# A change to a kernel

A Trainium2 kernel in raw Bass. Each change is traced through the code before it is run; then its result is given, and at the end why.

## The inputs

From the reference program:

~~~python
D_MODEL = 1024
BATCH = 1
SEQ = 256
DEPTH = 2
DEC_BATCH = 8
DEC_SEQ = 4
PAST_LEN = 2048
PAGE_SIZE = 128
SSD_HEAD_DIM = 64
SSD_INNER = D_MODEL
SSD_HEADS = SSD_INNER // SSD_HEAD_DIM
SSD_GROUPS = 2
SSD_HPG = SSD_HEADS // SSD_GROUPS
SSD_STATE = 128
SSD_CONV = 4
SSD_CHUNK = 128
SSD_CONV_DIM = SSD_INNER + 2 * SSD_GROUPS * SSD_STATE
SSD_IN = SSD_INNER + SSD_CONV_DIM + SSD_HEADS
RWKV_HEAD_DIM = 64
RWKV_DIM = D_MODEL
RWKV_HEADS = RWKV_DIM // RWKV_HEAD_DIM
RWKV_DECAY_LORA = 64
RWKV_A_LORA = 64
RWKV_GATE_LORA = 128
RWKV_IN = 3 * RWKV_DIM + RWKV_DECAY_LORA + RWKV_A_LORA + RWKV_GATE_LORA
RWKV_LN_EPS = 64e-5
MLA_HEADS = 8
MLA_NOPE = 128
MLA_ROPE = 64
MLA_QK = MLA_NOPE + MLA_ROPE
MLA_V = 128
MLA_Q_RANK = 512
MLA_KV_RANK = 256
MLA_IN = MLA_Q_RANK + MLA_KV_RANK + MLA_ROPE
MLA_OUT = MLA_HEADS * MLA_V
ROPE_BASE = 10000.0
Q_BLOCK = 128
IN_DIM = SSD_IN + RWKV_IN + MLA_IN
N_BRANCH = 3
D_FF = 2816
FFN_CONV = 3
NORM_EPS = 1e-6
~~~

The reference program's inputs, by name, type and shape:

~~~text
x_prompt: float32 [1, 256, 1024]
x_sample: float32 [8, 4, 1024]
cache_kv_latent: float32 [2, 160, 128, 256]
cache_k_rope: float32 [2, 160, 128, 64]
page_table: int32 [8, 16]
state_ssm: float32 [2, 8, 16, 64, 128]
state_ssm_conv: float32 [2, 8, 3, 1536]
state_rwkv: float32 [2, 8, 16, 64, 64]
state_rwkv_shift: float32 [2, 8, 3328]
state_ffn_conv: float32 [2, 8, 2, 5632]
norm_mix_g: float32 [2, 1024]
w_in: float32 [2, 1024, 6736]
ssd_conv_w: float32 [2, 4, 1536]
ssd_conv_b: float32 [2, 1536]
ssd_dt_bias: float32 [2, 16]
ssd_a_log: float32 [2, 16]
ssd_d: float32 [2, 16]
ssd_norm_g: float32 [2, 1024]
rwkv_shift_mu: float32 [2, 3328]
rwkv_w0: float32 [2, 1024]
rwkv_w_up: float32 [2, 64, 1024]
rwkv_a0: float32 [2, 1024]
rwkv_a_up: float32 [2, 64, 1024]
rwkv_g_up: float32 [2, 128, 1024]
rwkv_k_k: float32 [2, 1024]
rwkv_k_a: float32 [2, 1024]
rwkv_r_k: float32 [2, 16, 64]
rwkv_ln_g: float32 [2, 1024]
rwkv_ln_b: float32 [2, 1024]
mla_q_a_g: float32 [2, 512]
mla_w_q_b: float32 [2, 512, 8, 192]
mla_kv_a_g: float32 [2, 256]
mla_w_kb: float32 [2, 256, 8, 128]
mla_w_vb: float32 [2, 256, 8, 128]
mla_q_norm_g: float32 [2, 192]
mla_k_norm_g: float32 [2, 192]
w_gate: float32 [2, 1024, 3072]
b_gate: float32 [2, 3072]
w_o_ssd: float32 [2, 1024, 1024]
w_o_rwkv: float32 [2, 1024, 1024]
w_o_mla: float32 [2, 1024, 1024]
w_out: float32 [2, 1024, 1024]
norm_ffn_g: float32 [2, 1024]
ffn_w_up: float32 [2, 1024, 5632]
ffn_conv_w: float32 [2, 3, 5632]
ffn_conv_b: float32 [2, 5632]
ffn_w_down: float32 [2, 2816, 1024]
~~~

## The kernel

This version passes the check below. Parts that the changes do not touch are left out, as marked.

~~~python
from contextlib import ExitStack
import numpy as np
import concourse.bass as bass
from concourse import mybir
F32 = mybir.dt.float32
I32 = mybir.dt.int32
F32R = mybir.dt.float32r
ALU = mybir.AluOpType
ACT = mybir.ActivationFunctionType
AX = mybir.AxisListType
ds = bass.ds
P = 128
D = 1024
DT = D // P
SEQ = 256
DEPTH = 2
NB = 8
NS = 4
NSAM = NB * NS
T = SEQ + NSAM
# ... lines 21 to 28 left out
RT = RWKV_IN // P
HEADS, NOPE, ROPE, QRANK, KVRANK = 8, 128, 64, 512, 256
QK = NOPE + ROPE
D_FF = 2816
FT = D_FF // P
# ... lines 34 to 39 left out
RING = 3
BANK = 512
# ... lines 42 to 50 left out
PCOL = {}
# ... lines 52 to 66 left out
def const_array():
# ... lines 68 to 93 left out
    inv = np.float32(10000.0) ** (-np.arange(32, dtype=np.float32) / np.float32(32))
    cos, sin = np.zeros((P, 96), np.float32), np.zeros((P, 96), np.float32)
    for n, (first, rows) in enumerate(TOK):
# ... lines 97 to 111 left out
    def __init__(self, eng, sem, base=0):
        self.eng, self.sem, self.base, self.n = eng, sem, base, 0
# ... lines 114 to 120 left out
    def col(self, name, j=0, n=None, rows=P):
        at, width = CCOL[name]
        return self.const[0:rows, at + j:at + (width if n is None else j + n)]
# ... lines 124 to 126 left out
    def ldram(self, name):
        a = self.d[name]
        names = "abcdefg"[:len(a.shape) - 1]
        s = a[ds(self.layer, 1)]
        sp = " ".join(names)
        first = f"(l {names[0]})" if names else "l"
        return s.rearrange(f"l {sp} -> {first} {' '.join(names[1:])}")
class Stage:
# ... lines 135 to 143 left out
    def sem(self, name):
        s = self.nc.alloc_semaphore(name + self.tag)
        self.sems.append(s)
        return s
    def sb(self, name, shape, dt=F32):
        return self.ctx.enter_context(self.nc.sbuf_tensor(name + self.tag, shape, dt))
    def ps(self, name, shape, dt=F32):
        return self.ctx.enter_context(self.nc.psum_tensor(name + self.tag, shape, dt))
    def adopt(self, sems):
        self.sems += sems
# ... lines 154 to 171 left out
def load_x(nc, k):
    with Stage(nc) as st:
        x_tm = st.sb("x_tm", [P, 3, D])
        banks = st.ps("x_banks", [P, 8, BANK])
        loaded, transposed, copied = st.sem("x_loaded"), st.sem("x_transposed"), st.sem("x_copied")
# ... lines 177 to 204 left out
def round_unit(nc, act, ring, heads, loaded, multiplied, rounded, turn, slot, first, per=16, tiles=DT * 2):
    act.wait_ge(loaded[slot], (turn + 1) * per)
    if not first:
        act.wait_ge(multiplied, (turn - 1) * RING + (slot + 1))
    nc.scalar.copy(heads[:, slot, 0:tiles * P], ring[:, slot, 0:tiles * P]).then_inc(rounded, 1)
def rest_unit(ops, eng, ring, heads, rests, rounded, split, turn, slot, tiles=DT * 2):
    eng.wait_ge(rounded, turn * RING + (slot + 1))
    ops.tensor_tensor(rests[:, slot, 0:tiles * P], ring[:, slot, 0:tiles * P],
                            heads[:, slot, 0:tiles * P].bitcast(F32), ALU.subtract).then_inc(split, 1)
def product(nc, out, wh, wl, xh, xl, start, stop):
    nc.tensor.matmul(out, wh, xh, start=start, stop=False)
    nc.tensor.matmul(out, wh, xl, start=False, stop=False)
    return nc.tensor.matmul(out, wl, xh, start=False, stop=stop)
# ... lines 218 to 232 left out
def mla_project(nc, k):
    w = k.ldram("w_in")
    with Stage(nc) as st:
        ring, ring0 = st.sb("mla_w", [P, 3, DT, 256]), st.sb("mla_w_first_rest", [P, 6, 256])
        heads, rests = st.sb("mla_w_heads", [P, 2, DT, 256], F32R), st.sb("mla_w_rests", [P, 2, DT, 256], F32R)
        sq = st.sb("mla_sq", [P, 6, T])
        inv = k.latent_inverse
# ... lines 240 to 246 left out
        banks = st.ps("mla_banks", [P, 8, BANK])
        loaded = [st.sem(f"weights_loaded{i}") for i in range(4)]
# ... lines 249 to 253 left out
        rounded, split, kv_in = st.sem("weights_rounded"), st.sem("weights_split"), st.sem("w_kb_w_vb_loaded")
        made, kept, squared = st.sem("products_made"), st.sem("products_kept"), st.sem("squared")
        summed, inverse, scaled = st.sem("summed"), st.sem("inverse_root"), st.sem("scaled")
# ... lines 257 to 306 left out
                        last = nc.tensor.matmul(banks[:, n, 0:T], k.col("ones"), sq[:, t, :], start=t == t0, stop=t == t1 - 1)
# ... lines 308 to 400 left out
def mla_qkv(nc, k):
    with Stage(nc) as st:
# ... lines 403 to 408 left out
        sq = k.sq
        banks = st.ps("qkv_banks", [P, 8, BANK])
        loaded, step, gathered = st.sem("weights_loaded"), st.sem("dve_step"), st.sem("pages_gathered")
        k_made, v_made, q_made, q_kept, k_kept, v_kept = (st.sem(n) for n in ("k_rows_made", "v_rows_made", "q_rows_made", "q_kept", "k_kept", "v_kept"))
        gain_made, gain_kept = st.sem("gain_made"), st.sem("gain_T_kept")
        k_whole, q_rope, k_squared, q_squared, k_summed, q_summed, inverse, q_normed, k_normed = (st.sem(n) for n in (
            "k_rope_joined", "q_rotated", "k_squared", "q_squared", "k_summed", "q_summed", "inverse_root", "q_normed", "k_normed"))
# ... lines 416 to 430 left out
        with st.block() as block:
# ... lines 432 to 521 left out
            def _(act):
# ... lines 523 to 541 left out
                def norm_queries(n):
# ... lines 543 to 551 left out
                    one = ss[:, n, :, :]
# ... lines 553 to 634 left out
        banks = st.ps("attn_banks", [P, 8, BANK])
# ... lines 636 to 787 left out
def mla_absorb(nc, k):
    with Stage(nc) as st:
        kbT = st.sb("w_kb_T", [P, HEADS, KVRANK])
        sq = st.sb("new_key_sq", [NSAM, HEADS * NOPE])
# ... lines 792 to 794 left out
        banks = st.ps("absorb_banks", [P, 8, BANK])
        turned, t_kept, made, qa_kept = st.sem("kb_turned"), st.sem("kb_T_kept"), st.sem("qa_made"), st.sem("qa_kept")
        new_made, squared, summed, inverse, step = (st.sem(n) for n in ("new_keys_made", "new_squared", "new_summed", "new_inverse", "dve_step"))
        w_heads = st.sem("weight_heads_ready")
# ... lines 799 to 882 left out
def rwkv_sample_pool(nc, k, pool, step):
    c = Chain(pool, step)
    R, W, K, V, KK, KKA = range(6)
# ... lines 886 to 909 left out
def cache_attention(nc, k):
# ... lines 911 to 922 left out
    with Stage(nc) as st:
# ... lines 924 to 938 left out
        top, inv, diag = (reuse(1600 + 32 * n, 1, 32)[:, 0, :] for n in range(3))
        diag = diag[0:32, :]
        kpe_sq = k.samT[:, 0:2, :, :].rearrange("p a b c -> p (a b c)").rearrange("p (j c) -> p j c", c=ROPE)
        sq = st.sb("key_sq", [P, 2, KW + 32])
# ... lines 943 to 955 left out
        turned, headed, t_kept, keyed, scored, squared, summed, taken = (st.sem(n) for n in (
            "page_turned", "page_head_ready", "page_T_ready", "page_keys_made", "page_scored", "page_squared", "page_summed", "page_scores_kept"))
        rope_sq, rope_sum, tot, inverse = (st.sem(n) for n in ("rope_squared", "rope_summed", "sumsq_total", "inverse_root"))
        scaled, topped, top_turned, peaked, spread, shifted, exped = (st.sem(n) for n in (
# ... lines 960 to 979 left out
        with st.block() as block:
# ... lines 981 to 1024 left out
            def _(pe):
# ... lines 1026 to 1046 left out
                def finish(b, slot, at):
# ... lines 1048 to 1056 left out
                        nc.tensor.matmul(mbank[:, 288:320], k.const[0:32, CCOL["ones"][0]:CCOL["ones"][0] + P], diag[:, :],
                                         start=True, stop=True, skip_group_check=True).then_inc(spread, 1)
                    if at in VALUES:
# ... lines 1060 to 1063 left out
                        for j in range(*VALUES[at]):
                            g = j % 4
                            c = lat[:, slot, j, :] if j < PAGES else new_c1[:, :]
                            last = nc.tensor.matmul(mbank[32 * g:32 * g + 32, 0:LW], s[:, slot, j, :], c, start=j < 4, stop=j + 4 >= J,
                                                    skip_group_check=True)
# ... lines 1069 to 1216 left out
def ssd_project(nc, k):
    G, NZ, NX, NU = 2, 4, 6, 10
    ORDER = [NZ, NZ + 1, 0, NZ + 2, NZ + 3, 1, NZ + 4, NZ + 5, 2, 3, NU]
    AT = [ORDER.index(NZ + x) for x in range(NX)]
    W = 3 + SEQ + NB * (3 + NS)
    w = k.ldram("w_in")
    with Stage(nc) as st:
        ring = st.sb("w_ring", [P, RING, DT * G * P])
        heads, rests = st.sb("w_heads", [P, RING, DT * G * P], F32R), st.sb("w_rests", [P, RING, DT * G * P], F32R)
        raw = st.sb("xbc_padded", [P, RING, G, W])
# ... lines 1227 to 1232 left out
        v_ready, inverse, normed, y_out, y_back, y_turned = (st.sem(n) for n in (
            "var_ready", "inverse_root", "y_normed", "y_stored", "y_back", "y_turned"))
        banks = st.ps("ssd_banks", [P, 8, BANK])
        loaded = [st.sem(f"weights_loaded{r}") for r in range(RING)]
        piece_in = [st.sem(f"first_piece_loaded{q}") for q in range(3)]
        piece_rounded, piece_split = st.sem("first_pieces_rounded"), st.sem("first_pieces_split")
        rounded, split = st.sem("weights_rounded"), st.sem("weights_split")
        def piece(buf, q):
            return buf[:, 0, 2 * q * G * P:2 * (q + 1) * G * P]
        made, freed, step = (st.sem(n) for n in ("unit_made", "unit_evacuated", "dve_step"))
# ... lines 1243 to 1248 left out
        with st.block() as block:
# ... lines 1250 to 1270 left out
            def _(pe):
# ... lines 1272 to 1305 left out
                pe.wait_ge(split, NU + 1)
# ... lines 1307 to 1312 left out
            def _(act):
# ... lines 1314 to 1319 left out
                def heads_of(u):
                    round_unit(nc, act, ring, heads, loaded, made, rounded, u // RING, u % RING, u < RING)
# ... lines 1322 to 1324 left out
                act.wait_ge(loaded[0], 16)
                nc.scalar.copy(piece(heads, 3), piece(ring, 3)).then_inc(rounded, 1)
                act.wait_ge(v_ready, 1)
                nc.scalar.activation(stat2[:, :], stat2[:, :], ACT.Ln, bias=k.col("rwkv_eps"), scale=1.0 / 64).then_inc(inverse, 1)
                act.wait_ge(inverse, 1)
                nc.scalar.activation(stat2[:, :], stat2[:, :], ACT.Exp, scale=-0.5).then_inc(inverse, 1)
# ... lines 1331 to 1355 left out
            def _(dve):
# ... lines 1357 to 1364 left out
                for q in range(3):
                    dve.wait_ge(piece_rounded, q + 1)
                    nc.vector.tensor_tensor(piece(rests, q), piece(ring, q), piece(heads, q).bitcast(F32), ALU.subtract).then_inc(piece_split, 1)
                dve.wait_ge(rounded, 1)
                nc.vector.tensor_tensor(piece(rests, 3), piece(ring, 3), piece(heads, 3).bitcast(F32), ALU.subtract).then_inc(split, 1)
# ... lines 1370 to 1372 left out
                nc.vector.tensor_copy(k.o_mla[:, :, SEQ:T], banks[:, 6, 0:HEADS * NSAM].rearrange("p (h c) -> p h c", h=HEADS)).then_inc(v_kept, 1)
                rest_unit(nc.vector, dve, ring, heads, rests, rounded, split, 0, 1)
                def keep_last(x):
                    r, t0 = x % RING, 2 * x
                    c(nc.vector.tensor_copy(sample[:, r, :, :, 0:3], k.sconv_T[:, t0:t0 + 2, :].rearrange("p g (b j) -> p g b j", j=3)))
                    dve.wait_ge(freed, AT[x] + 1)
                    nc.vector.tensor_copy(last_T[:, t0:t0 + 2, 0:3], raw[:, r, :, SEQ:SEQ + 3]).then_inc(kept, 1)
                    nc.vector.tensor_copy(last_T[:, t0:t0 + 2, 3:27].rearrange("p g (b j) -> p g b j", j=3), sample[:, r, :, :, NS:NS + 3]).then_inc(kept, 1)
                def convolve(x):
                    r, t0 = x % RING, 2 * x
# ... lines 1383 to 1396 left out
                for x in range(NX):
                    for u in range(max(2, 2 * x + 1), min(2 * x + 3, NU + 1)):
                        rest_unit(nc.vector, dve, ring, heads, rests, rounded, split, u // RING, u % RING)
                    if x == 3:
                        dve.wait_ge(y_turned, 1)
                        for t in range(DT):
                            last = nc.vector.tensor_scalar(k.o_rwkv[:, t, SEQ:T], banks[:, 7, t * NSAM:(t + 1) * NSAM],
                                                           k.par("rwkv_ln_g", t), k.par("rwkv_ln_b", t), ALU.mult, ALU.add)
                        c(last)
                        c(nc.vector.tensor_tensor(k.o_rwkv[:, :, SEQ:T], k.o_rwkv[:, :, SEQ:T], k.sam_bonus[:, :, :], ALU.add))
                        nc.vector.tensor_tensor(k.o_rwkv[:, :, SEQ:T], k.o_rwkv[:, :, SEQ:T], k.sam_gate[:, :, :], ALU.mult)
# ... lines 1408 to 1410 left out
                        keep_last(x + 1)
                    convolve(x)
def merge(nc, k):
    N = 3 * DT
# ... lines 1415 to 1425 stand in the diff
        made, gated, joined, step = (st.sem(n) for n in ("unit_made", "gate_ready", "unit_joined", "dve_step"))
        branches = (("w_o_rwkv", k.o_rwkv, 1), ("w_o_mla", k.o_mla, 2), ("w_o_ssd", k.yT, 0))
        sq, inv = merged, gate
        squared, summed, inverse, y_ready = (st.sem(n) for n in ("squared", "squares_summed", "inverse_root", "ssd_normed"))
# ... lines 1430 to 1437 left out
        with st.block() as block:
            @block.sync
            def _(sp):
                for u in range(NU):
                    r = u % RING
                    if u >= RING:
                        sp.wait_ge(split, u - RING + 1)
                    for g in range(2):
                        if u < N:
                            br, d = u // DT, u % DT
                            src = wg[:, gate_tile(u) * P:(gate_tile(u) + 1) * P] if g == 0 else k.ldram(branches[br][0])[:, d * P:(d + 1) * P]
                        else:
                            d = 2 * (u - N) + g
                            src = k.ldram("w_out")[:, d * P:(d + 1) * P]
                        if u == 0:
                            for half in range(2):
                                q = 2 * g + half
                                sp.dma_start(piece(ring, q).rearrange("p (t n) -> p t n", n=P),
                                             src[half * HALF:(half + 1) * HALF].rearrange("(t p) n -> p t n", p=P)).then_inc(loaded[0] if g else piece_in[q], 16)
# ... lines 1457 to 1464 stand in the diff
                        last = nc.tensor.matmul(banks[:, 6 + g, 0:T], k.col("ones"), sq[:, 4 * g + t, :], start=t == 0, stop=t == 3)
                    last.then_inc(summed, 1)
                for u in range(NU):
                    r, br = u % RING, u // DT
                    if u == 3:
                        pe.wait_ge(inverse, 2)
                    if u:
                        pe.wait_ge(split, u + 1)
                    if u >= 4:
                        pe.wait_ge(joined, u - 3)
                    for g in range(2):
                        if u == 0 and g == 1:
                            pe.wait_ge(split, 1)
                        if g == 0 and u < N:
                            xh, xl = k.hh, k.hl
                        else:
                            if u % DT == 0:
                                pe.wait_ge(out_split, br + 1 if br < 3 else 3 + DT)
                            xh, xl = oh[:, br % 2, :, :], ol[:, br % 2, :, :]
                        for t in range(DT):
                            if u == 0 and g == 0 and t % 4 == 0:
                                pe.wait_ge(piece_split, t // 4 + 1)
                            c = slice((g * DT + t) * P, (g * DT + t + 1) * P)
# ... lines 1488 to 1493 stand in the diff
                    if u < NU:
                        round_unit(nc, act, ring, heads, loaded, made, rounded, u // RING, u % RING, u < RING, per=32)
                for g in range(2):
                    nc.scalar.activation(sq[:, 4 * g:4 * g + 4, :], k.yT[:, 4 * g:4 * g + 4, :], ACT.Square).then_inc(squared, 1)
# ... lines 1498 to 1500 left out
                act.wait_ge(loaded[0], 32)
                nc.scalar.copy(heads[:, 0, 2 * HALF:4 * HALF], ring[:, 0, 2 * HALF:4 * HALF]).then_inc(rounded, 1)
                nc.scalar.copy(oh[:, 0, :, :], branches[0][1][:, :, :]).then_inc(out_rounded, 1)
                heads_of(1)
                for g in range(2):
                    act.wait_ge(summed, g + 1)
                    nc.scalar.activation(inv[:, g, :], banks[:, 6 + g, 0:T], ACT.Ln, bias=k.col("eps"), scale=1.0 / 512).then_inc(inverse, 1)
                act.wait_ge(inverse, 2)
                nc.scalar.activation(inv[:, :, :], inv[:, :, :], ACT.Exp, scale=-0.5).then_inc(inverse, 1)
                for u in range(N):
# ... lines 1511 to 1516 left out
                    heads_of(u + 2)
# ... lines 1518 to 1520 left out
                    if u >= 2:
                        act.wait_ge(joined, u - 1)
                    nc.scalar.activation(gate[:, u % 2, :], banks[:, 2 * (u % 4), 0:T], ACT.Sigmoid, bias=k.par("b_gate", gate_tile(u))).then_inc(gated, 1)
                    if u >= 2 * DT + 1:
                        act.wait_ge(joined, u)
                        nc.scalar.copy(oh[:, 1, u - 1 - 2 * DT, :], merged[:, u - 1 - 2 * DT, :]).then_inc(out_rounded, 1)
                act.wait_ge(joined, N)
# ... lines 1528 to 1533 stand in the diff
                def rests_of(u):
                    if u < NU:
                        rest_unit(nc.vector, dve, ring, heads, rests, rounded, split, u // RING, u % RING)
                def merged_rest(d):
                    dve.wait_ge(out_rounded, 3 + d + 1)
                    nc.vector.tensor_tensor(ol[:, 1, d, :], merged[:, d, :], oh[:, 1, d, :].bitcast(F32), ALU.subtract).then_inc(out_split, 1)
                for q in range(2):
                    dve.wait_ge(piece_rounded, q + 1)
                    nc.vector.tensor_tensor(piece(rests, q), piece(ring, q), piece(heads, q).bitcast(F32), ALU.subtract).then_inc(piece_split, 1)
                dve.wait_ge(rounded, 1)
                nc.vector.tensor_tensor(rests[:, 0, 2 * HALF:4 * HALF], ring[:, 0, 2 * HALF:4 * HALF],
                                        heads[:, 0, 2 * HALF:4 * HALF].bitcast(F32), ALU.subtract).then_inc(split, 1)
                dve.wait_ge(out_rounded, 1)
                nc.vector.tensor_tensor(ol[:, 0, :, :], branches[0][1][:, :, :], oh[:, 0, :, :].bitcast(F32), ALU.subtract).then_inc(out_split, 1)
                rests_of(1)
# ... lines 1549 to 1552 left out
                for u in range(N):
                    d = u % DT
                    if u in SPLIT_AT:
                        br = SPLIT_AT[u]
                        dve.wait_ge(out_rounded, br + 1)
                        nc.vector.tensor_tensor(ol[:, br % 2, :, :], branches[br][1][:, :, :], oh[:, br % 2, :, :].bitcast(F32), ALU.subtract).then_inc(out_split, 1)
                    rests_of(u + 2)
# ... lines 1560 to 1563 left out
                    if u < DT:
                        nc.vector.tensor_tensor(merged[:, d, :], ps, gate[:, u % 2, :], ALU.mult).then_inc(joined, 1)
                    else:
                        c(nc.vector.tensor_tensor(term[:, :], ps, gate[:, u % 2, :], ALU.mult))
                        nc.vector.tensor_tensor(merged[:, d, :], merged[:, d, :], term[:, :], ALU.add).then_inc(joined, 1)
                        dve.wait_ge(joined, u + 1)
                for d in (DT - 2, DT - 1):
# ... lines 1571 to 1605 stand in the diff
        last2 = last_T[:, :, :].rearrange("p (g t) c -> p g t c", g=2)
        state2 = k.fconv_T[:, :, :].rearrange("p (g t) c -> p g t c", g=2)
        def down(u):
            return ((0, 0), (1, 0), (0, 1), (1, 1))[u - FT] if u < FT + 4 else ((u - FT) // 2, (u - FT) % 2)
        with st.block() as block:
# ... lines 1611 to 1632 stand in the diff
                        pe.wait_ge(freed, (i - 1) * RING + r + 1)
                    for g in range(2):
                        for t in range(DT):
# ... lines 1636 to 1643 stand in the diff
                    r, (d, half) = u % RING, down(u)
                    if d == 0:
                        pe.wait_ge(act_split, FT if half else HT)
                    pe.wait_ge(split, u + 1)
                    if d >= 2 and half == 0:
# ... lines 1649 to 1655 stand in the diff
                        q = u - FT - 1
                        pe.wait_ge(freed, FT)
                        if q >= 6:
                            pe.wait_ge(rows_kept, q - 5)
                        for i in range(4):
# ... lines 1661 to 1663 left out
            def _(act):
                def silu(u, r):
                    act.wait_ge(convolved, u + 1)
                    nc.scalar.activation(gate[:, r, 0:W - 2], acc[:, r, 0, 0:W - 2], ACT.Silu).then_inc(silu_done, 1)
                def round_product(u, r):
# ... lines 1669 to 1679 stand in the diff
                    if isinstance(i, int) and u + 2 >= FT:
                        heads_of(*ahead(i, r), tiles=HT)
                    else:
                        heads_of(*ahead(i, r))
# ... lines 1684 to 1687 left out
                    nc.scalar.copy(raw[:, r, :, 2:2 + SEQ], src[:, :, 0:SEQ])
# ... lines 1689 to 1699 left out
                for u in range(FT, FT + ND):
                    if u + 2 < FT + ND:
                        heads_of((u + 2) // RING, (u + 2) % RING, False, tiles=HT)
                    q = u - FT - 1
                    if 0 <= q < 11:
# ... lines 1705 to 1709 left out
                        c = slice(q * BANK, (q + 1) * BANK)
                        act.dma_start(k.ldram("p_ffn_conv").rearrange("o j c -> (o j) c")[:, c], rows[0:2, q % 3, :]).then_inc(stored[q % 3], 16)
                        act.dma_start(k.ldram("s_ffn_conv").rearrange("b j c -> (b j) c")[:, c], rows[2:2 + 2 * NB, q % 3, :]).then_inc(stored[q % 3], 16)
                for r in range(3):
                    act.wait_ge(stored[r], 32 * len(range(r, 11, 3)))
            @block.vector
            def _(dve):
# ... lines 1717 to 1731 stand in the diff
                rests_of(0, 1)
                PER = 3
                def product_rest(u, r):
                    dve.wait_ge(act_rounded, u + 1)
                    one = (slice(None), ds(u, 1), slice(None))
                    nc.vector.tensor_tensor(al[one].rearrange("p o t -> p (o t)"), prod[:, r, :],
                                            ah[one].bitcast(F32).rearrange("p o t -> p (o t)"), ALU.subtract).then_inc(act_split, 1)
                def finish(u, r):
                    dve.wait_ge(silu_done, u + 1)
                    nc.vector.tensor_tensor(prod[:, r, 0:SEQ], gate[:, r, 0:SEQ], acc[:, r, 1, 0:SEQ], ALU.mult)
                    nc.vector.tensor_tensor(prod[:, r, SEQ:T].rearrange("p (b s) -> p b s", s=NS), gate_s[:, r, :, 0:NS],
                                            acc_s[:, r, 1, :, 0:NS], ALU.mult).then_inc(unit_done, 1)
                def unit(i, r, first):
                    u = i * RING + r
                    if isinstance(i, int) and u + 2 >= FT:
                        rests_of(*ahead(i, r)[0:2], tiles=HT)
# ... lines 1748 to 1756 left out
                    for j in range(3):
                        for g in range(2):
                            at = PCOL["ffn_conv_w01"][0] + j * 2 * FT if j < 2 else PCOL["ffn_conv_w2"][0]
                            tap = k.params[:, ds(u + (at + g * FT), 1)]
                            bias = k.params[:, ds(u + (PCOL["ffn_conv_b"][0] + g * FT), 1)]
# ... lines 1762 to 1776 left out
                dve.wait_ge(act_split, FT - 3)
# ... lines 1778 to 1780 left out
                for u in range(FT, FT + ND):
# ... lines 1782 to 1784 left out
                    if half:
                        dve.wait_ge(made, u + 1)
                        nc.vector.tensor_tensor(k.xT[:, d, :], banks[:, 6 + d % 2, 0:T], k.xT[:, d, :], ALU.add).then_inc(added, 1)
# ... lines 1788 to 1790 left out
        banks = st.ps("x_banks", [P, 6, BANK])
# ... lines 1792 to 1810 left out
def norm_squares(nc, src, sq, squared):
    for d in range(DT):
        nc.scalar.activation(sq[:, d, :], src[:, d, :], ACT.Square).then_inc(squared, 1)
def norm_sum(nc, k, pe, total, sq, squared, summed):
    for d in range(DT):
        pe.wait_ge(squared, d + 1)
        last = nc.tensor.matmul(total, k.col("ones"), sq[:, d, :], start=d == 0, stop=d == DT - 1, skip_group_check=True)
    last.then_inc(summed, 1)
def norm_inverse(nc, k, act, total, inv, summed, inverse):
    act.wait_ge(summed, 1)
    nc.scalar.activation(inv, total, ACT.Ln, bias=k.col("eps"), scale=1.0 / D).then_inc(inverse, 1)
    act.wait_ge(inverse, 1)
    nc.scalar.activation(inv, inv, ACT.Exp, scale=-0.5).then_inc(inverse, 1)
def norm_scale(nc, k, dve, src, gain, sq, inv, inverse, scaled):
    dve.wait_ge(inverse, 2)
    for d in range(DT):
        nc.vector.scalar_tensor_tensor(sq[:, d, :], src[:, d, :], k.par(gain, d), inv, ALU.mult, ALU.mult).then_inc(scaled, 1)
def norm_heads(nc, act, sq, heads, scaled, headed):
    for d in range(DT):
        act.wait_ge(scaled, d + 1)
        nc.scalar.copy(heads[:, d, :], sq[:, d, :]).then_inc(headed, 1)
def norm_rests(nc, dve, sq, heads, rests, headed, rested):
    for d in range(DT):
        dve.wait_ge(headed, d + 1)
        nc.vector.tensor_tensor(rests[:, d, :], sq[:, d, :], heads[:, d, :].bitcast(F32), ALU.subtract).then_inc(rested, 1)
def rwkv_enter(nc, k):
    UNITS = [24, 25] + list(range(8, 16)) + list(range(0, 8)) + list(range(16, 24))
    N = len(UNITS)
# ... lines 1839 to 1848 left out
    KK = {10: 0, 12: 1, 16: 2, 19: 3}
# ... lines 1850 to 1857 left out
    with Stage(nc) as st:
        ring = st.sb("w_ring", [P, RING, DT * P])
        heads, rests = st.sb("w_heads", [P, RING, DT * P], F32R), st.sb("w_rests", [P, RING, DT * P], F32R)
# ... lines 1861 to 1866 left out
        inv = squares[:, 1, :]
        last_T = st.sb("last_u", [P, RT, 1 + NB])
        keep_mu, keep_ka = st.sb("one_minus_mu", [P, RT]), st.sb("one_minus_k_a", [P, DT])
        sq = k.o_rwkv
# ... lines 1871 to 1875 left out
        banks = st.ps("u_banks", [P, 8, BANK])
        total, turn_shift = banks[:, 6, 0:T], banks[:, 6, T:T + RT * NB]
        loaded = [st.sem(f"weights_loaded{r}") for r in range(RING)]
        rounded, split = st.sem("weights_rounded"), st.sem("weights_split")
# ... lines 1880 to 1884 left out
        squared, summed, inverse, scaled, headed, rested = (st.sem(n) for n in (
# ... lines 1886 to 1891 left out
        cum_ready, before, to_end, e_before, e_end, samples_kept = (st.sem(n) for n in (
            "decay_sums_ready", "sum_before_ready", "sum_to_end_ready", "exp_before", "exp_to_end", "kk_samples_kept"))
# ... lines 1894 to 1917 left out
        def two(buf, p, cols=slice(None)):
            return buf[:, 2 * p:2 * p + 2, cols]
        prompt = slice(0, SEQ)
        with st.block() as block:
# ... lines 1922 to 2052 left out
            def _(act):
# ... lines 2054 to 2101 left out
                def k_factor(p):
                    if p >= 2:
                        act.wait_ge(bonus_sum, 2 * p - 2)
                    for i in range(2):
                        d = 2 * p + i
                        last = nc.scalar.activation(pairs[:, p % 2, i, :], k.aT[:, d, :], ACT.Identity,
                                                    bias=keep_ka[:, d:d + 1], scale=k.par("rwkv_k_a", d))
# ... lines 2109 to 2290 left out
def rwkv_tiles(nc, k):
    CHUNKS = SEQ // CH
    with Stage(nc) as st:
        def flat(buf):
            return buf.rearrange("p a b -> p (a b)")[:, 0:CHUNKS * BANK].rearrange("p (c n) -> p c n", n=BANK)
        L, Ln, X, Y, Z, BR, KR, v_tm = (st.sb(n, [P, CHUNKS, BANK]) for n in ("L", "L_level", "X", "Y", "Z", "BR", "KR", "v_tm"))
# ... lines 2297 to 2300 left out
        TA, TK, G, R = X, Z, L, Ln
# ... lines 2302 to 2304 left out
        banks = st.ps("tile_banks", [P, 8, BANK])
        made = {n: st.sem(f"{n}_made") for n in ("v", "l", "ka", "br", "kav", "kr", "alpha", "x", "z", "y_inv", "bend", "ta", "tk",
                                                 "kend", "g", "r", "h", "s", "y", "y_state", "st")}
# ... lines 2308 to 2340 left out
        def tiles(buf, g):
# ... lines 2342 to 2583 left out
                copied = gather_pages(sp, k, GATHER["tiles"], gathered)
# ... lines 2585 to 2588 left out
def ssd_tiles(nc, k):
    SAM = 2
    cols = [slice(first, first + rows) for first, rows in TOK]
    with Stage(nc) as st:
# ... lines 2593 to 2604 left out
        banks = st.ps("ssd_banks", [P, 8, BANK])
# ... lines 2606 to 2626 left out
        with st.block() as block:
            @block.tensor
            def _(pe):
                ident = k.col("ident")
                def one(out, lhs, rhs):
# ... lines 2632 to 2856 left out
            def _(dve):
# ... lines 2858 to 2869 left out
                def scaled(n, slot, made, first):
# ... lines 2871 to 2960 left out
                sp.wait_ge(p_kept, 1)
                sp.dma_start(k.ldram("p_ssm").rearrange("o (t h) p n -> (o h p) t n", h=2), xdd[:, 0, :].rearrange("p (t n) -> p t n", n=P)).then_inc(p_out, 16)
                sp.wait_ge(s_out, 16 * NB)
                sp.wait_ge(p_out, 16)
# ... lines 2965 to 2975 stand in the diff
        gates, cache = ExitStack(), ExitStack()
        with rw:
            sb = sb_in(gates, "right")
            k.gT, k.bonusT = sb("gT", [P, DT, SEQ]), sb("bonusT", [P, DT, SEQ])
            sb = sb_in(rw)
            k.decays = sb("decay_operands", [P, 3, DT, SEQ])
            k.alphaT, k.betaT, k.kendT = (k.decays[:, n, :, :] for n in range(3))
            k.aT = sb("aT_then_bendT", [P, DT, T])
            k.bendT = k.aT
            k.chunk_decay = sb("chunk_decay", [P, DT, SEQ // CH])
            k.first_in, k.state_stored = nc.alloc_semaphore("first_mla_weights_loaded"), nc.alloc_semaphore("prompt_state_stored")
            rwkv_enter(nc, k)
            k.first_w, k.state_rows = sb_in(gates, "right")("mla_w_first", [P, 2, 256]), sb_in(gates, "right")("prompt_state_rows", [P, DT, 64])
            rwkv_tiles(nc, k)
        k.o_mla = sb_in(lay)("o_mla", [P, HEADS, T])
        k.yT, k.qa = sb_in(lay)("ssd_yT", [P, DT, T]), sb_in(lay)("qa", [P, 2, NB, 32])
        under_y = k.yT[:, :, :].rearrange("p a b -> p (a b)")
        with ExitStack() as ml:
            sb = sb_in(ml)
            k.ckvT, k.kpe_rT = sb("ckvT", [P, 2, T]), sb("kpe_rT", [ROPE, T])
            k.kpe_tm, k.new_c = sb("kpe_tm", [P, 3, ROPE]), sb("new_c", [P, KVRANK])
            k.w_kb, k.qr = sb("w_kb", [P, 2, HEADS * NOPE]), sb("qr", [P, 2, NB, 32])
            k.w_vb = under_y[:, 0:2 * HEADS * NOPE].rearrange("p (r e) -> p r e", r=2)
            k.new_scores = under_y[:, 2 * HEADS * NOPE:DT * T].rearrange("p (b c) -> p b c", b=NB)
            with ExitStack() as m1:
                sb = sb_in(m1)
                k.qnT, k.qrT = sb("qnT", [P, HEADS, T]), sb("qrT", [ROPE, HEADS, T])
                with ExitStack() as m2:
                    sb = sb_in(m2)
# ... lines 3005 to 3007 left out
                    gates.close()
                    k.sq, k.gain_T = sb("qk_sq", [P, 2, HEADS, QK]), sb("qk_gain_T", [P, 2])
# ... lines 3010 to 3017 left out
                    k.rows_back = nc.alloc_semaphore("rwkv_rows_back")
# ... lines 3019 to 3021 left out
                k.wh, k.wl = (cache.enter_context(nc.sbuf_tensor(n, [P, 2, WQ], F32R, side="right")) for n in ("w_kb_head", "w_kb_rest"))
                k.in_b = [nc.alloc_semaphore(f"blocks_loaded{i}") for i in range(BLK)]
                k.in_rb = [nc.alloc_semaphore(f"rope_blocks_loaded{h}") for h in range(2)]
                k.in_r = nc.alloc_semaphore("rope_keys_loaded")
                k.q_headed, k.q_split = nc.alloc_semaphore("query_heads_ready"), nc.alloc_semaphore("query_split")
                mla_absorb(nc, k)
            cache_attention(nc, k)
        cache.close()
        with ExitStack() as sd:
            sb = sb_in(sd)
# ... lines 3032 to 3039 stand in the diff
    for name, shape in (("page_latents", (NB, 32, PAGES, 4 * KVRANK)), ("page_ropes", (NB, 32, PAGES // 2, 4, 2, ROPE))):
        dram[name] = nc.dram_tensor(name, shape, F32, kind="Internal").ap()
    k.y_by_head = dram["scratch_y"].rearrange("r c -> (r c)").rearrange("(h r d) -> h r d", h=16, d=64)
    with ExitStack() as ctx:
        def sb(name, shape, dt=F32):
            return ctx.enter_context(nc.sbuf_tensor(name, shape, dt))
        k.const = sb("const", [P, NCONST])
        k.params = sb("params", [P, 4 * P])
        k.xT = sb("xT", [P, DT, T])
        k.hh, k.hl = sb("h_heads_T", [P, DT, T], F32R), sb("h_rests_T", [P, DT, T], F32R)
        k.shift_T = sb("shift_T", [P, RT, NB])
        k.sconv_T = sb("sconv_T", [P, CT, 3 * NB])
# ... lines 3052 to 3096 left out
~~~

## The check

Each version is built for the chip and then run in the instruction-level simulator with its race detector on. The run must end, and the outputs must be finite and agree with the reference within bounds. A version can fail by a data race, a semaphore race, a deadlock, NaN or inf, wrong values, a read of memory that it has not written, or a refusal by the build. The simulator fills memory that was never written with NaN and refuses most reads of bytes that still belong to an earlier tile.

## Change 1, to the kernel above

~~~diff
--- before.py
+++ after.py
@@ -1415,11 +1415,14 @@
     NU = N + DT // 2
     wg = k.ldram("w_gate")
     with Stage(nc) as st:
+        merged = st.sb("merged", [P, DT, T])
         ring = st.sb("w_ring", [P, RING, 2 * DT * P])
         heads, rests = st.sb("w_heads", [P, RING, 2 * DT * P], F32R), st.sb("w_rests", [P, RING, 2 * DT * P], F32R)
         oh, ol = st.sb("out_heads", [P, 2, DT, T], F32R), st.sb("out_rests", [P, 2, DT, T], F32R)
         gate, term = st.sb("gate", [P, 2, T]), st.sb("gated", [P, T])
-        merged = st.sb("merged", [P, DT, T])
+        x_sq = ring[:, 1:3, :].rearrange("p r n -> p (r n)")[:, 0:DT * T].rearrange("p (d t) -> p d t", d=DT)
+        up_ring, up_heads, up_rests = first_up_unit(k)
+        x_squared, x_summed, x_logged = (st.sem(n) for n in ("x_squared", "x_squares_summed", "x_logarithm"))
         banks = st.ps("merge_banks", [P, 8, BANK])
         loaded = [st.sem(f"weights_loaded{r}") for r in range(RING)]
         rounded, split, out_rounded, out_split = (st.sem(n) for n in ("weights_rounded", "weights_split", "outputs_rounded", "outputs_split"))
@@ -1457,8 +1460,17 @@
                             continue
                         sp.dma_start(ring[:, r, g * DT * P:(g + 1) * DT * P].rearrange("p (t n) -> p t n", n=P),
                                      src.rearrange("(t p) n -> p t n", p=P)).then_inc(loaded[r], 16)
+                sp.wait_ge(out_split, 1)
+                for g in range(2):
+                    sp.dma_start(up_ring[:, g * DT * P:(g + 1) * DT * P].rearrange("p (t n) -> p t n", n=P),
+                                 k.ldram("ffn_w_up")[:, g * D_FF:g * D_FF + P].rearrange("(t p) n -> p t n", p=P)).then_inc(k.up_loaded[0], 16)
             @block.tensor
             def _(pe):
+                def sum_squares(j):
+                    pe.wait_ge(x_squared, j + 1)
+                    for d in (2 * j, 2 * j + 1):
+                        last = nc.tensor.matmul(banks[:, 0, 0:T], k.col("ones"), x_sq[:, d, :], start=d == 0, stop=d == DT - 1, skip_group_check=True)
+                    return last
                 for g in range(2):
                     pe.wait_ge(squared, g + 1)
                     for t in range(4):
@@ -1488,6 +1500,11 @@
                             last = product(nc, banks[:, 2 * (u % 4) + g, 0:T], heads[:, r, c], rests[:, r, c],
                                            xh[:, t, :], xl[:, t, :], t == 0, t == DT - 1)
                     last.then_inc(made, 1)
+                    if u == NU - 2:
+                        sum_squares(0)
+                        sum_squares(1)
+                sum_squares(2)
+                sum_squares(3).then_inc(x_summed, 1)
             @block.scalar
             def _(act):
                 def heads_of(u):
@@ -1528,6 +1545,19 @@
                 nc.scalar.copy(oh[:, 1, DT - 1, :], merged[:, DT - 1, :]).then_inc(out_rounded, 1)
                 for u in range(N + 2, NU):
                     heads_of(u)
+                nc.scalar.activation(k.x_inverse[:, 0:1], k.col("ones")[:, 0:1], ACT.Ln)
+                def square_pair(j):
+                    act.wait_ge(joined, N + j + 1)
+                    nc.scalar.activation(x_sq[:, 2 * j:2 * j + 2, :], k.xT[:, 2 * j:2 * j + 2, :], ACT.Square).then_inc(x_squared, 1)
+                square_pair(0)
+                act.wait_ge(k.up_loaded[0], 32)
+                nc.scalar.copy(up_heads, up_ring).then_inc(k.up_rounded, 1)
+                for j in range(1, 4):
+                    square_pair(j)
+                act.wait_ge(x_summed, 1)
+                nc.scalar.activation(k.x_inverse, banks[:, 0, 0:T], ACT.Ln, bias=k.col("eps"), scale=1.0 / D).then_inc(x_logged, 1)
+                act.wait_ge(x_logged, 1)
+                nc.scalar.activation(k.x_inverse, k.x_inverse, ACT.Exp, scale=-0.5)
             @block.vector
             def _(dve):
                 c = Chain(dve, step)
@@ -1571,35 +1601,42 @@
                     merged_rest(d)
                 for u in range(N, NU):
                     rests_of(u + 2)
+                    if u == NU - 2:
+                        dve.wait_ge(k.up_rounded, 1)
+                        nc.vector.tensor_tensor(up_rests, up_ring, up_heads.bitcast(F32), ALU.subtract).then_inc(k.up_split, 1)
                     dve.wait_ge(made, u + 1)
                     d = 2 * (u - N)
                     nc.vector.tensor_tensor(k.xT[:, d:d + 2, :], banks[:, 2 * (u % 4):2 * (u % 4) + 2, 0:T], k.xT[:, d:d + 2, :], ALU.add).then_inc(joined, 1)
+def first_up_unit(k):
+    return [a[:, :, :].rearrange("p d t -> p (d t)")[:, 0:2 * DT * P] for a in (k.o_rwkv, k.hh, k.hl)]
 def ffn(nc, k):
     W = 2 + SEQ + NB * (2 + NS)
     HT, ND = FT // 2, 2 * DT
     wu = k.ldram("ffn_w_up")
     with Stage(nc) as st:
-        ring = st.sb("w_ring", [P, RING, 2 * DT * P])
-        heads, rests = st.sb("w_heads", [P, RING, 2 * DT * P], F32R), st.sb("w_rests", [P, RING, 2 * DT * P], F32R)
-        raw = st.sb("up_padded", [P, RING, 2, W])
+        UNIT = 2 * DT * P
+        ring12, heads12, rests12 = st.sb("w_ring", [P, 2, UNIT]), st.sb("w_heads", [P, 2, UNIT], F32R), st.sb("w_rests", [P, 2, UNIT], F32R)
+        ring, heads, rests = ([one, two[:, 0, :], two[:, 1, :]] for one, two in zip(first_up_unit(k), (ring12, heads12, rests12)))
+        nh, nl = st.sb("normed_heads_T", [P, DT, T], F32R), st.sb("normed_rests_T", [P, DT, T], F32R)
         work = st.sb("squares_then_conv", [P, RING * 3 * W])
         sq = work[:, 0:DT * T].rearrange("p (d t) -> p d t", d=DT)
         acc = work[:, 0:RING * 2 * W].rearrange("p (r g w) -> p r g w", r=RING, g=2)
         gate = work[:, RING * 2 * W:RING * 3 * W].rearrange("p (r w) -> p r w", r=RING)
+        raw = st.sb("up_padded", [P, RING, 2, W])
         prod = st.sb("ffn_product", [P, RING, T])
         ah, al = st.sb("ffn_act_heads", [P, FT, T], F32R), st.sb("ffn_act_rests", [P, FT, T], F32R)
         last_T = st.sb("conv_last", [P, 2 * FT, 2 + 2 * NB])
         rows = st.sb("conv_last_rows", [2 + 2 * NB, 3, BANK])
         banks = st.ps("ffn_banks", [P, 8, BANK])
-        loaded = [st.sem(f"weights_loaded{r}") for r in range(RING)]
-        rounded, split, act_rounded, act_split = (st.sem(n) for n in ("weights_rounded", "weights_split", "product_rounded", "product_split"))
+        loaded, rounded, split = k.up_loaded, k.up_rounded, k.up_split
+        st.adopt(loaded + [rounded, split])
+        act_rounded, act_split = st.sem("product_rounded"), st.sem("product_split")
         made, freed, convolved, silu_done, unit_done = (st.sem(n) for n in ("unit_made", "unit_evacuated", "unit_convolved", "silu_ready", "unit_done"))
         step, kept, turned, rows_kept = (st.sem(n) for n in ("dve_step", "pads_zero", "rows_turned", "rows_kept"))
         stored = [st.sem(f"rows_stored{r}") for r in range(3)]
         added = st.sem("x_added")
-        squared, summed, inverse, scaled, headed, rested = (st.sem(n) for n in (
-            "squared", "squares_summed", "inverse_root_ready", "norm_scaled", "norm_headed", "norm_rested"))
-        total, inv = banks[:, 7, 0:T], prod[:, 0, :]
+        scaled, headed, rested = (st.sem(n) for n in ("norm_scaled", "norm_headed", "norm_rested"))
+        inv = k.x_inverse
         sample = raw[:, :, :, 2 + SEQ:W].rearrange("p r g (b s) -> p r g b s", s=2 + NS)
         gate_s = gate[:, :, 2 + SEQ:W].rearrange("p r (b s) -> p r b s", s=2 + NS)
         acc_s = acc[:, :, :, 2 + SEQ:W].rearrange("p r g (b s) -> p r g b s", s=2 + NS)
@@ -1611,22 +1648,23 @@
             @block.sync
             def _(sp):
                 def unit(i, r, first):
+                    if first and r == 0:
+                        return
                     if not first:
                         sp.wait_ge(split, (i - 1) * RING + r + 1)
                     for g in range(2):
-                        sp.dma_start(ring[:, r, g * DT * P:(g + 1) * DT * P].rearrange("p (t n) -> p t n", n=P),
+                        sp.dma_start(ring[r][:, g * DT * P:(g + 1) * DT * P].rearrange("p (t n) -> p t n", n=P),
                                      wu[:, ds((i * RING + r) * P + g * D_FF, P)].rearrange("(t p) n -> p t n", p=P)).then_inc(loaded[r], 16)
                 rounds(FT, RING, unit)
                 for u in range(FT, FT + ND):
                     r, (d, half) = u % RING, down(u)
                     sp.wait_ge(split, u - RING + 1)
                     for q, (t0, t1) in enumerate(((0, 6), (6, HT))):
-                        sp.dma_start(ring[:, r, t0 * P:t1 * P].rearrange("p (t n) -> p t n", n=P),
+                        sp.dma_start(ring[r][:, t0 * P:t1 * P].rearrange("p (t n) -> p t n", n=P),
                                      k.ldram("ffn_w_down")[(half * HT + t0) * P:(half * HT + t1) * P, d * P:(d + 1) * P].rearrange(
                                          "(t p) n -> p t n", p=P)).then_inc(loaded[r], 16)
             @block.tensor
             def _(pe):
-                norm_sum(nc, k, pe, total, sq, squared, summed)
                 def unit(i, r, first):
                     pe.wait_ge(split, i * RING + (r + 1))
                     if not first:
@@ -1636,8 +1674,8 @@
                             if first and r == 0 and g == 0:
                                 pe.wait_ge(rested, t + 1)
                             c = slice((g * DT + t) * P, (g * DT + t + 1) * P)
-                            last = product(nc, banks[:, 2 * r + g, 0:T], heads[:, r, c], rests[:, r, c],
-                                           k.hh[:, t, :], k.hl[:, t, :], t == 0, t == DT - 1)
+                            last = product(nc, banks[:, 2 * r + g, 0:T], heads[r][:, c], rests[r][:, c],
+                                           nh[:, t, :], nl[:, t, :], t == 0, t == DT - 1)
                     last.then_inc(made, 1)
                 rounds(FT, RING, unit)
                 for u in range(FT, FT + ND):
@@ -1649,7 +1687,7 @@
                         pe.wait_ge(added, d - 1)
                     for t in range(HT):
                         c = slice(t * P, (t + 1) * P)
-                        last = product(nc, banks[:, 6 + d % 2, 0:T], heads[:, r, c], rests[:, r, c], ah[:, half * HT + t, :],
+                        last = product(nc, banks[:, 6 + d % 2, 0:T], heads[r][:, c], rests[r][:, c], ah[:, half * HT + t, :],
                                        al[:, half * HT + t, :], half == 0 and t == 0, half == 1 and t == HT - 1)
                     last.then_inc(made, 1)
                     if 1 <= u - FT < 12:
@@ -1669,11 +1707,11 @@
                     act.wait_ge(unit_done, u + 1)
                     nc.scalar.copy(ah[:, ds(u, 1), :].rearrange("p o t -> p (o t)"), prod[:, r, :]).then_inc(act_rounded, 1)
                 def heads_of(i, r, first, tiles=2 * DT):
-                    round_unit(nc, act, ring, heads, loaded, made, rounded, i, r, first, per=32, tiles=tiles)
-                norm_squares(nc, k.xT, sq, squared)
-                norm_inverse(nc, k, act, total, inv, summed, inverse)
-                heads_of(0, 0, True)
-                norm_heads(nc, act, sq, k.hh, scaled, headed)
+                    act.wait_ge(loaded[r], (i + 1) * 32)
+                    if not first:
+                        act.wait_ge(made, (i - 1) * RING + r + 1)
+                    nc.scalar.copy(heads[r][:, 0:tiles * P], ring[r][:, 0:tiles * P]).then_inc(rounded, 1)
+                norm_heads(nc, act, sq, nh, scaled, headed)
                 heads_of(0, 1, True)
                 def unit(i, r, first):
                     u = i * RING + r
@@ -1717,15 +1755,14 @@
                 nc.vector.memset(raw[:, :, :, 0:2], 0.0).then_inc(kept, 1)
                 dve.wait_ge(kept, 1)
                 def rests_of(i, r, tiles=2 * DT):
-                    rest_unit(nc.vector, dve, ring, heads, rests, rounded, split, i, r, tiles=tiles)
+                    dve.wait_ge(rounded, i * RING + r + 1)
+                    n = slice(0, tiles * P)
+                    nc.vector.tensor_tensor(rests[r][:, n], ring[r][:, n], heads[r][:, n].bitcast(F32), ALU.subtract).then_inc(split, 1)
                 def norm_rest(d):
                     dve.wait_ge(headed, d + 1)
-                    nc.vector.tensor_tensor(k.hl[:, d, :], sq[:, d, :], k.hh[:, d, :].bitcast(F32), ALU.subtract).then_inc(rested, 1)
-                dve.wait_ge(inverse, 2)
+                    nc.vector.tensor_tensor(nl[:, d, :], sq[:, d, :], nh[:, d, :].bitcast(F32), ALU.subtract).then_inc(rested, 1)
                 for d in range(DT):
                     nc.vector.scalar_tensor_tensor(sq[:, d, :], k.xT[:, d, :], k.par("norm_ffn_g", d), inv, ALU.mult, ALU.mult).then_inc(scaled, 1)
-                    if d == 1:
-                        rests_of(0, 0)
                     if d >= 1:
                         norm_rest(d - 1)
                 norm_rest(DT - 1)
@@ -2965,11 +3002,11 @@
 def layer_program(nc, k):
     def sb_in(scope, side="left"):
         return lambda name, shape: scope.enter_context(nc.sbuf_tensor(name, shape, F32, side=side))
-    with ExitStack() as lay:
+    with ExitStack() as layer, ExitStack() as lay:
         rw = ExitStack()
         k.fT = sb_in(rw)("fT", [P, RT, T])
+        k.o_rwkv = sb_in(layer, "right")("o_rwkv", [P, DT, T])
         sb = sb_in(lay, "right")
-        k.o_rwkv = sb("o_rwkv", [P, DT, T])
         k.y_rows = k.o_rwkv[:, :, :].rearrange("p a b -> p (a b)")[:, 0:2 * D].rearrange("p (n d) -> p n d", n=2)
         k.sam_bonus, k.sam_gate = sb("sam_bonus", [P, DT, NSAM]), sb("sam_gate", [P, DT, NSAM])
         k.samT = sb("samT", [P, 6, DT, NSAM])
@@ -3032,8 +3069,12 @@
             k.zT, k.xbcT, k.dtT = sb("silu_zT", [P, DT, T]), sb("xbcT", [P, CT, T]), sb("dtT", [SSD_HEADS, T])
             ssd_project(nc, k)
             ssd_tiles(nc, k)
+        k.up_loaded = [nc.alloc_semaphore(f"up_weights_loaded{r}") for r in range(RING)]
+        k.up_rounded, k.up_split = nc.alloc_semaphore("up_weights_rounded"), nc.alloc_semaphore("up_weights_split")
+        k.x_inverse = k.sconv_T[:, :, :].rearrange("p a b -> p (a b)")
         merge(nc, k)
-    ffn(nc, k)
+        lay.close()
+        ffn(nc, k)
 def hybrid_trunk(nc, dram):
     k = Kit(nc, dram)
     k.vec_rows = dram["scratch_vec"].rearrange("r n c -> (r n c)").rearrange("(n h r d) -> n h r d", n=6, h=16, d=64)
~~~

### Trace

1. Hunks in order.
- merge allocations: `merged` moves first; `x_sq` views ring slots 1 and 2 as [P, 8, 288]; `up_ring, up_heads, up_rests` view `k.o_rwkv`, `k.hh`, `k.hl`; semaphores `x_squared`, `x_summed`, `x_logged`.
- merge SP: waits `out_split` 1, two DMAs into `up_ring`, 16 each on `k.up_loaded[0]`.
- merge PE: `sum_squares` into `banks[:, 0, 0:T]`, pairs 0 and 1 after unit NU-2, pairs 2 and 3 last.
- merge ACT: a one-column Ln into `k.x_inverse`, squares into `x_sq`, copy into `up_heads`, then Ln and Exp into `k.x_inverse`.
- merge DVE: `up_rests` at u = NU-2, increments `k.up_split`.
- `first_up_unit`; ffn: slot 0 aliased, slots 1 and 2 local, new `nh`, `nl`, adopted semaphores, `inv = k.x_inverse`.
- ffn SP skips unit 0; PE drops `norm_sum`, reads `nh`, `nl`; ACT drops squares, inverse and `heads_of(0, 0)`; DVE drops the `inverse` wait and `rests_of(0, 0)`.
- `layer_program`: `o_rwkv` outlives `lay`; semaphores allocated; `x_inverse` views `sconv_T`.

2. Numbers. DT = 8, T = 288, N = 24, NU = 28. `x_sq` covers 2304 columns: all 2048 of slot 1 and 256 of slot 2. Pair j covers columns 576j to 576j+575, so pairs 0 to 2 sit in slot 1 and pair 3 crosses into slot 2. The up views take 2048 of 2304 columns. SSD_CONV_DIM is 1536, 12 tiles, and 12 × 24 = 288 matches T; the definition of CT is left out.

3. Can the DMA into `o_rwkv` overtake its readers? ACT reads it in `copy(oh[:, 0, :, :], branches[0][1]...)` with `out_rounded` 1. DVE waits for that, reads it, and increments `out_split` to 1. SP's wait on `out_split` 1 covers both, and the first increment is that instruction. Ordered.

4. Do the squares clobber ring slots still read? Slot 1 last serves unit 25, slot 2 unit 26, and unit 27 uses slot 0. DVE tail order: u=24 `rests_of(26)`, add giving `joined` 25; u=25 `rests_of(27)`, add 26; u=26 `up_rests`, add 27; u=27 add 28. `rests_of(25)` runs at u=23. `square_pair(0)` waits `joined` 25, whose add waited `made` 25 and follows `rests_of(26)`. `square_pair(3)` waits `joined` 28, which follows `made` 28; unit 27 waited `split` 28, so `rests_of(25)` and `rests_of(26)` are complete. For pair 1, `joined` 26 follows `made` 26, and unit 25 waited `split` 26, the completion of `rests_of(25)`. For pair 0, `made` 25 implies `split` 25; `rests_of(25)` precedes the add on DVE by several instructions, on a queue the Trainium skill's page PSUM — Partial Sum Buffer calls strict FIFO. The slot 1 DMA and ACT's read are covered through `rounded` 27, awaited by `rests_of(26)` before that add. Completion of `rests_of(25)` rests on queue order plus the left-out waits of lines 1560 to 1563, so this point is weaker than the rest.

5. Bank 0. Unit 24 writes banks 0 and 1, read by the add giving `joined` 25. `sum_squares(0)` waits `x_squared` 1, which follows `joined` 25. Units 25, 26, 27 use banks 2-3, 4-5, 6-7, so unit 27's `start=True` matmuls clear other banks only and the open group in bank 0 survives. Flags: start at d=0, stop at d=7. ACT's last sigmoid read of bank 0 is u=20, long before. The final Ln waits `x_summed` 1; DVE is then done with bank 0.

6. `up_heads` overwrites `k.hh`, last read by PE at unit 23 (g=0). The copy follows `square_pair(0)`'s wait on `joined` 25, which implies `made` 25. `up_rests` into `k.hl` follows DVE's own wait on `made` 26 and `up_rounded` 1, the latter carrying `up_loaded[0]` 32. Both closed.

7. A cycle? PE after unit 26 needs `x_squared` 2, hence `joined` 26 and the up copy. `joined` 26 needs `made` 26 and `rests_of(27)`, which needs `rounded` 28 from `heads_of(27)`; ACT issues that before the squares, needing `made` 25 and a load gated on `split` 25. The up DMAs follow that load on SP. DVE at u=26 needs `up_rounded`, issued after pair 0. Unit 27, `joined` 27, 28, pairs 2 and 3 follow. No cycle.

8. `k.x_inverse` has three ACT writers. First `activation(k.x_inverse[:, 0:1], k.col("ones")[:, 0:1], ACT.Ln)`, with no `then_inc`. Later `activation(k.x_inverse, banks[:, 0, 0:T], ACT.Ln...)` rewrites column 0. Is the first write ordered before the second? The first carries no semaphore. The second waits `x_summed` 1, which PE raises after `x_squared` 4, an increment attached to a later ACT instruction. So the chain runs through the completion of a later instruction on the same FIFO queue, with five ACT instructions between. That skill page says engine-attached increments fire on completion; whether a later completion on ScalarE implies the earlier one, the Trainium skill does not say outright. The pair is write after write, not the read after write that the page VectorE: DVE Perf Modes warns of. The Exp is guarded by `x_logged` 1. The one-column Ln has no `bias` argument, as the Exp calls have none; ln 1 = 0 is finite. Earlier readers of `sconv_T` lie in `ssd_project`, a previous stage.

9. Stage boundary. ffn's DVE reads `inv` with no wait, and the Exp has no increment. This rests on the barrier at the end of the stage; lines 154 to 171 are left out. `k.xT`, written in merge and read in ffn, depends on the same boundary. Whether `sconv_T` is reloaded per layer is also in left-out lines; it holds per-layer conv state, already consumed.

10. ffn counts. Entry values: `loaded[0]` 32, `rounded` 1, `split` 1. Unit 0: PE waits `split` 1, met, then `rested` t+1 for `nh`, `nl`, written by `norm_heads` and `norm_rest`. `heads_of(0, 1)` waits `loaded[1]` 32, gives `rounded` 2; `rests_of(0, 1)` waits 2, gives `split` 2. Unit 3: SP waits `split` 1, reloads slot 0, `loaded[0]` 64 = (1+1)·32, ACT waits `made` 1. Last unit 37: slot 1, turn 12, 13 × 32 = 416. The counts equal the old ones, provided merge's exit clears only its own `sems`; `adopt` hands them to ffn. The waits on `summed`, `inverse`, `squared` are removed, and their producers are gone too. The write of `sq` no longer has earlier readers. `prod[:, 0, :]` is no longer `inv`.

11. Space. ffn drops 3 × 8192 bytes and adds `nh`, `nl` 18432 and the live `o_rwkv` 9216: 3072 bytes of growth. Allocation order: `o_rwkv` is first on the right side, so `lay.close()` frees above it. Merge adds nothing. ACT writing F32R and DMA into F32 `o_rwkv` involve no DMA cast.

12. Weighing. No fault is certain. Possible ones: a race report on the unsignalled column-0 write of step 8 or on pair 0 against `rests_of(25)` in step 4, then space. The riskiest new access is the squares over ring slot 1, closed by `act.wait_ge(joined, N + j + 1)`. The forecast is a pass.

Verdict before the run: it passes the check (chance of passing: 70 in 100).

### Result

The version passed the check.

## Why change 1 passed

A near version read memory that it had not written, or went out of bounds:

~~~text
RuntimeError: Attempt to read data for sbuf tensor w_first_heads_12 (id: 151) accessed memory that's potentially conflicting with
  - o_mla_and_ssd_yT (line 3005, 
~~~

From that version to this one (the hunks that bear on the fault; 5 others are left out):

~~~diff
--- before.py
+++ after.py
@@ -1422,6 +1422,5 @@
         gate, term = st.sb("gate", [P, 2, T]), st.sb("gated", [P, T])
         x_sq = ring[:, 1:3, :].rearrange("p r n -> p (r n)")[:, 0:DT * T].rearrange("p (d t) -> p d t", d=DT)
-        up_ring, up_heads = k.branch_pair[:, 0:2 * DT * P], k.branch_pair[:, 2 * DT * P:4 * DT * P].bitcast(F32R)
-        up_rests = merged[:, :, :].rearrange("p d t -> p (d t)")[:, 0:2 * DT * P].bitcast(F32R)
+        up_ring, up_heads, up_rests = first_up_unit(k)
         x_squared, x_summed, x_logged = (st.sem(n) for n in ("x_squared", "x_squares_summed", "x_logarithm"))
         banks = st.ps("merge_banks", [P, 8, BANK])
@@ -1609,4 +1608,6 @@
                     d = 2 * (u - N)
                     nc.vector.tensor_tensor(k.xT[:, d:d + 2, :], banks[:, 2 * (u % 4):2 * (u % 4) + 2, 0:T], k.xT[:, d:d + 2, :], ALU.add).then_inc(joined, 1)
+def first_up_unit(k):
+    return [a[:, :, :].rearrange("p d t -> p (d t)")[:, 0:2 * DT * P] for a in (k.o_rwkv, k.hh, k.hl)]
 def ffn(nc, k):
     W = 2 + SEQ + NB * (2 + NS)
@@ -1615,10 +1616,7 @@
     with Stage(nc) as st:
         UNIT = 2 * DT * P
-        first_w, first_h = st.sb("w_first", [P, UNIT]), st.sb("w_first_heads", [P, UNIT], F32R)
-        prod = st.sb("ffn_product", [P, RING, T])
-        beside = st.sb("beside_first_weights", [P, 2 * DT * T + 2 * NB * 32 - 2 * UNIT - RING * T])
-        first_r = st.sb("w_first_rests", [P, UNIT], F32R)
         ring12, heads12, rests12 = st.sb("w_ring", [P, 2, UNIT]), st.sb("w_heads", [P, 2, UNIT], F32R), st.sb("w_rests", [P, 2, UNIT], F32R)
-        ring, heads, rests = ([one[:, :], two[:, 0, :], two[:, 1, :]] for one, two in ((first_w, ring12), (first_h, heads12), (first_r, rests12)))
+        ring, heads, rests = ([one, two[:, 0, :], two[:, 1, :]] for one, two in zip(first_up_unit(k), (ring12, heads12, rests12)))
+        nh, nl = st.sb("normed_heads_T", [P, DT, T], F32R), st.sb("normed_rests_T", [P, DT, T], F32R)
         work = st.sb("squares_then_conv", [P, RING * 3 * W])
         sq = work[:, 0:DT * T].rearrange("p (d t) -> p d t", d=DT)
@@ -3004,9 +3003,9 @@
     def sb_in(scope, side="left"):
         return lambda name, shape: scope.enter_context(nc.sbuf_tensor(name, shape, F32, side=side))
-    with ExitStack() as lay:
+    with ExitStack() as layer, ExitStack() as lay:
         rw = ExitStack()
         k.fT = sb_in(rw)("fT", [P, RT, T])
+        k.o_rwkv = sb_in(layer, "right")("o_rwkv", [P, DT, T])
         sb = sb_in(lay, "right")
-        k.o_rwkv = sb("o_rwkv", [P, DT, T])
         k.y_rows = k.o_rwkv[:, :, :].rearrange("p a b -> p (a b)")[:, 0:2 * D].rearrange("p (n d) -> p n d", n=2)
         k.sam_bonus, k.sam_gate = sb("sam_bonus", [P, DT, NSAM]), sb("sam_gate", [P, DT, NSAM])
@@ -3026,7 +3025,6 @@
             k.first_w, k.state_rows = sb_in(gates, "right")("mla_w_first", [P, 2, 256]), sb_in(gates, "right")("prompt_state_rows", [P, DT, 64])
             rwkv_tiles(nc, k)
-        k.branch_pair = sb_in(lay)("o_mla_and_ssd_yT", [P, 2 * DT * T])
-        k.o_mla, k.yT = (k.branch_pair[:, n * DT * T:(n + 1) * DT * T].rearrange("p (d t) -> p d t", d=DT) for n in range(2))
-        k.qa = sb_in(lay)("qa", [P, 2, NB, 32])
+        k.o_mla = sb_in(lay)("o_mla", [P, HEADS, T])
+        k.yT, k.qa = sb_in(lay)("ssd_yT", [P, DT, T]), sb_in(lay)("qa", [P, 2, NB, 32])
         under_y = k.yT[:, :, :].rearrange("p a b -> p (a b)")
         with ExitStack() as ml:
@@ -3076,5 +3074,6 @@
         k.x_inverse = k.sconv_T[:, :, :].rearrange("p a b -> p (a b)")
         merge(nc, k)
-    ffn(nc, k)
+        lay.close()
+        ffn(nc, k)
 def hybrid_trunk(nc, dram):
     k = Kit(nc, dram)
~~~

The easiest place to break is the hand-over of FFN unit 0. `merge` loads, rounds and splits it, and `ffn` reads it without writing it again. The deciding rule comes from the check and the message: most reads are refused while the bytes still belong to another tensor.

`first_up_unit(k)` returns views of `k.o_rwkv`, `k.hh` and `k.hl`, and both stages call it, so writer and reader use the same tensors. All three outlive `merge`: `k.hh` and `k.hl` are allocated in `hybrid_trunk`, `k.o_rwkv = sb_in(layer, "right")(...)` survives `lay.close()`, and `ffn(nc, k)` runs inside `layer`.

The near version wrote the heads into `k.branch_pair[:, 2 * DT * P:4 * DT * P]`, ended `lay`, and allocated `w_first_heads` in `ffn`. Its padding `beside_first_weights` (4608 + 512 − 4096 − 864 = 160 columns) was likely sized to make the addresses line up. Nothing wrote unit 0 under the new name, so the bytes still belonged to `o_mla_and_ssd_yT`, the pair the message names. The reader was likely the first `product` matmul on `heads[r][:, c]`. With matching addresses a chip would likely read the right bytes (not run).

The trace in hindsight. Steps 3 and 6 ordered the writers of the up views, which is not the fault the message reports. Steps 1 and 11 held the facts that decided it: slot 0 aliased in `ffn`, and `o_rwkv` kept live at a small net growth of `ffn` (27648 − 24576 = 3072 bytes). The trace never stated that both stages must use the same tensors, and step 12 ranked the squares as riskiest instead. Step 4 passed over the printed `dve.wait_ge(joined, u + 1)` at u = 23, which follows `rests_of(25)`. Steps 2 (CT), 4, 9 and 10 (`adopt`) rested on left-out lines. The pass settles space and, for the simulator alone, the unsignalled column-0 write, pair 0 and the stage boundary; on a chip, not run.

To carry over. When one stage prefills a buffer that the next stage reads, check that both reach it through the same allocated tensor and that its scope stays open across both. Most reads through a new allocation placed on the same addresses, before anything writes it, are refused by the simulator as reads of another tensor's bytes.
